# A change to a kernel

A Trainium2 kernel in Tile. Each change is traced through the code before it is run; then its result is given, and at the end why.

## The inputs

From the reference program:

~~~python
D_MODEL = 2048
BATCH = 1
SEQ = 256
DEPTH = 1
MIX_WIDTH = D_MODEL
ATTN_WIDTH = MIX_WIDTH // 2
CONV_WIDTH = MIX_WIDTH - ATTN_WIDTH
HEAD_DIM = 128
N_HEADS = ATTN_WIDTH // HEAD_DIM
CONV_GROUP = 128
N_CONV_GROUPS = CONV_WIDTH // CONV_GROUP
CONV_K = 3
IN_WIDTH = 3 * ATTN_WIDTH + 3 * CONV_WIDTH
MOBA_BLOCK = 256
MOBA_TOPK = 3
Q_CHUNK = 32
D_FF = 5632
FFN_CONV_K = 3
EPS = 1e-6
NEG_INF = -1e30
kernel_name = "hybrid_moba_shortconv_convffn_block"
_drawn_inputs = setup_inputs
def setup_inputs(seed: int = 0) -> dict:
    key = jax.random.key(seed)
    ks = jax.random.split(key, 20)
    f32 = jnp.float32
    nrm = lambda k, shape, s: jax.random.normal(k, shape, f32) * s
    gain = lambda k, shape: 1.0 + 0.02 * jax.random.normal(k, shape, f32)
    return {
        "x": jax.random.normal(ks[0], (BATCH, SEQ, D_MODEL), f32),
        "c": jax.random.normal(ks[1], (BATCH, D_MODEL), f32),
        "w_ada": nrm(ks[2], (DEPTH, D_MODEL, 6 * D_MODEL), 0.5 * D_MODEL ** -0.5),
        "b_ada": nrm(ks[3], (DEPTH, 6 * D_MODEL), 0.02),
        "norm1_g": gain(ks[4], (DEPTH, D_MODEL)),
        "w_in": nrm(ks[5], (DEPTH, D_MODEL, IN_WIDTH), D_MODEL ** -0.5),
        "q_norm_g": gain(ks[6], (DEPTH, HEAD_DIM)),
        "k_norm_g": gain(ks[7], (DEPTH, HEAD_DIM)),
        "conv_w": nrm(ks[8], (DEPTH, CONV_K, CONV_WIDTH), CONV_K ** -0.5),
        "conv_b": nrm(ks[9], (DEPTH, CONV_WIDTH), 0.02),
        "attn_out_g": gain(ks[10], (DEPTH, ATTN_WIDTH)),
        "conv_out_g": gain(ks[11], (DEPTH, CONV_WIDTH)),
        "w_out": nrm(ks[12], (DEPTH, MIX_WIDTH, D_MODEL), MIX_WIDTH ** -0.5),
        "norm2_g": gain(ks[13], (DEPTH, D_MODEL)),
        "w_ffn_up": nrm(ks[14], (DEPTH, D_MODEL, 2 * D_FF), D_MODEL ** -0.5),
        "ffn_conv_w": nrm(ks[15], (DEPTH, FFN_CONV_K, 2 * D_FF), FFN_CONV_K ** -0.5),
        "ffn_conv_b": nrm(ks[16], (DEPTH, 2 * D_FF), 0.02),
        "w_ffn_down": nrm(ks[17], (DEPTH, D_FF, D_MODEL), D_FF ** -0.5),
    }
def setup_inputs(seed=0):
    import zlib
    import numpy as np
    out = dict(_drawn_inputs(seed))
    spreads = {}
    factors = {'norm1_g': 7.366,
     'q_norm_g': 8.0,
     'k_norm_g': 8.0,
     'conv_b': 8.0,
     'attn_out_g': 8.0,
     'conv_out_g': 8.0,
     'norm2_g': 8.0,
     'ffn_conv_b': 8.0}
    for name, (base, spread) in spreads.items():
        noise = np.random.default_rng([zlib.crc32(name.encode()), seed]).standard_normal(out[name].shape)
        drawn = base * np.exp(spread * noise) if base else spread * noise
        out[name] = __import__('jax').numpy.asarray(drawn.astype(out[name].dtype))
    for name, factor in factors.items():
        out[name] = (out[name] * factor).astype(out[name].dtype)
    return out
~~~

## The kernel

This version passes the check below.

~~~python
from contextlib import ExitStack
import concourse.bass as bass
import concourse.tile as tile
from concourse import mybir
from concourse.masks import make_identity
from concourse._compat import with_exitstack
F32 = mybir.dt.float32
F32R = mybir.dt.float32r
AF = mybir.ActivationFunctionType
ALU = mybir.AluOpType
AX = mybir.AxisListType
P = 128
D = 2048
S = 256
NK = D // P
ATT = 1024
HD = 128
NH = 8
DFF = 5632
EPS = 1e-6
SCALE = HD ** -0.5
NEG = -1e30
SH1, SC1, G1, SH2, SC2, G2 = range(6)
@with_exitstack
def tile_block(
    ctx: ExitStack,
    tc: tile.TileContext,
    x, c, w_ada, b_ada, norm1_g, w_in, q_norm_g, k_norm_g, conv_w, conv_b,
    attn_out_g, conv_out_g, w_out, norm2_g, w_up, fcw, fcb, w_down, out,
):
    nc = tc.nc
    mm = nc.tensor.matmul
    act = nc.scalar.activation
    V = nc.vector
    const = ctx.enter_context(tc.tile_pool(name="const", bufs=1))
    sb = ctx.enter_context(tc.tile_pool(name="sb", bufs=1))
    ps = ctx.enter_context(tc.tile_pool(name="ps", bufs=1, space=bass.MemoryType.PSUM))
    ctx.enter_context(tc.manual_schedule())
    def bank(name):
        return ps.tile([P, 512], F32, tag="b", bufs=8, name=name)
    def t2k(name, dt=F32):
        return sb.tile([P, 512], dt, tag="t2k", bufs=N_T2K, name=name)
    def t1k(name, dt=F32):
        return sb.tile([P, 256], dt, tag="t1k", bufs=N_T1K, name=name)
    def small(n, name):
        return sb.tile([P, n], F32, tag="small", bufs=16, name=name, padded_shape=[P, 32])
    N_T2K, N_T1K, N_RAW, N_HL = 52, 8, 4, 3
    def rows(name, srcs):
        n = sum(r for _, r in srcs)
        t = const.tile([n, P], F32, name=name)
        at = 0
        for src, r in srcs:
            nc.scalar.dma_start(t[at:at + r, :], src.rearrange("(r p) -> r p", p=P))
            at += r
        return t, n
    vc, _ = rows("vc", [(c[0], 16)])
    ident = const.tile([P, P], F32, name="ident")
    make_identity(nc, ident)
    ones = const.tile([P, P], F32, name="ones")
    nc.vector.memset(ones, 1.0)
    c32 = const.tile([P, P], F32, name="c32")
    nc.vector.memset(c32, 1.0 / 32.0)
    mask = const.tile([P, 384], F32, name="mask")
    nc.gpsimd.memset(mask, 0.0)
    for a in (0, 256):
        nc.gpsimd.affine_select(out=mask[:, a:a + 128], in_=mask[:, a:a + 128],
                                compare_op=ALU.is_ge, fill=NEG, base=0,
                                pattern=[[-1, 128]], channel_multiplier=1)
    def to_cols(v, n, name):
        p = bank("pv_" + name)
        nc.tensor.transpose(p[:, :n], v[:n, :], ident[:n, :n])
        t = const.tile([P, n], F32, name=name)
        V.tensor_copy(t, p[:, :n])
        return t
    def rsqrt_a(ss, n, scale):
        m, t = small(n, "rsm"), small(n, "rst")
        V.tensor_scalar(m, ss, scale, EPS, op0=ALU.mult, op1=ALU.add)
        act(t, m, AF.Sqrt)
        return m, t
    def rsqrt_b(r, m, t):
        V.reciprocal(out=r, in_=t)
        V.scalar_tensor_tensor(out=t, in0=r, scalar=-0.5, in1=r, op0=ALU.mult, op1=ALU.mult)
        V.tensor_tensor(out=t, in0=t, in1=m, op=ALU.mult)
        V.scalar_tensor_tensor(out=r, in0=t, scalar=1.5, in1=r, op0=ALU.add, op1=ALU.mult)
    def rsqrt(r, ss, n, scale):
        rsqrt_b(r, *rsqrt_a(ss, n, scale))
    pending, ready = [], []
    def want(issue):
        pending.append(issue)
    def load_next():
        if pending:
            t = sb.tile([P, 4, 512], F32, tag="raw", bufs=N_RAW, name="raw")
            pending.pop(0)(t)
            ready.append(t)
    def take():
        t = ready.pop(0)
        return t
    def w_load(w, k0, nk, cols):
        def issue(t):
            if len(cols) == 1:
                a, n = cols[0]
                nc.sync.dma_start(
                    t[:, :nk, :n], w[0, k0 * P:(k0 + nk) * P, a:a + n].rearrange("(k p) f -> p k f", p=P))
            else:
                at = 0
                for a, n in cols:
                    nc.sync.dma_start(
                        t[:, :nk, at:at + n],
                        w[0, k0 * P:(k0 + nk) * P, a:a + n].rearrange("(k p) f -> p k f", p=P))
                    at += n
        return issue
    splits, halfway = [], []
    def split_hi(nk):
        t = take()
        hi = sb.tile([P, 4, 512], F32R, tag="hi", bufs=N_HL, name="hi")
        act(hi[:, :nk], t[:, :nk], AF.Copy)
        halfway.append((t, hi, nk))
    def split_lo():
        t, hi, nk = halfway.pop(0)
        lo = sb.tile([P, 4, 512], F32R, tag="lo", bufs=N_HL, name="lo")
        V.tensor_tensor(out=lo[:, :nk], in0=t[:, :nk], in1=hi[:, :nk].bitcast(F32), op=ALU.subtract)
        splits.append((hi, lo))
        load_next()
    csil = const.tile([P, NK], F32, name="csil")
    crep = const.tile([P, NK, 32], F32, name="crep")
    A1 = const.tile([P, NK], F32, name="A1")
    B1 = const.tile([P, NK], F32, name="B1")
    A2 = const.tile([P, NK], F32, name="A2")
    B2 = const.tile([P, NK], F32, name="B2")
    class Ada:
        def __init__(self, part, c0, pe, n=512):
            self.part, self.c0, self.pe, self.n = part, c0, pe, n
            self.rows = 2048 // n
            self.tiles = NK // self.rows
            self.nch = n // P
            self.acc = None
        def want(self, r):
            a = self.part * D + self.c0 * P
            k0 = r * self.rows
            def issue(t):
                nc.sync.dma_start(self.view(t), w_ada[0, k0 * P:(k0 + self.rows) * P, a:a + self.n]
                                  .rearrange("(k p) f -> p k f", p=P))
            return issue
        def view(self, t):
            return t.rearrange("p a b -> p (a b)").rearrange("p (k f) -> p k f", f=self.n)
        def consume(self, r):
            t = self.view(take())
            if self.pe:
                if r == 0:
                    self.acc = bank(f"ada{self.part}_{self.c0}")[:, :self.n]
                for j in range(self.rows):
                    q = 32 * (j % 4)
                    mm(self.acc[q:q + 32, :], crep[:, self.rows * r + j, :], t[:, j, :],
                       start=(r == 0 and j < 4), stop=(r == self.tiles - 1 and j >= self.rows - 4),
                       tile_position=(0, q))
            else:
                if r == 0:
                    self.acc = t2k(f"ada{self.part}_{self.c0}")[:, :self.n]
                for j in range(self.rows):
                    i = self.rows * r + j
                    if i == 0:
                        V.tensor_scalar(self.acc, t[:, j, :], csil[:, i:i + 1], None, op0=ALU.mult)
                    else:
                        V.scalar_tensor_tensor(out=self.acc, in0=t[:, j, :], scalar=csil[:, i:i + 1],
                                               in1=self.acc, op0=ALU.mult, op1=ALU.add)
            load_next()
        def evac(self):
            if self.pe:
                ev = t2k(f"adae{self.part}_{self.c0}")[:, :self.n]
                act(ev, self.acc, AF.Copy)
                self.acc = ev
            if self.part in (G1, G2):
                self.bias = t2k(f"gb{self.part}_{self.c0}")
                a = self.part * D + self.c0 * P
                nc.sync.dma_start(self.bias, b_ada[0:1, a:a + self.n].to_broadcast([P, self.n]))
        def cols(self):
            m = self.nch
            p = bank(f"adac{self.part}_{self.c0}")
            for k in range(m):
                nc.tensor.transpose(p[:, k * P:(k + 1) * P], self.acc[:, k * P:(k + 1) * P], ident)
            z = small(4, "adaz")[:, :m]
            if self.pe:
                V.tensor_reduce(out=z, in_=p[:, :self.n].rearrange("p (k j r) -> p k j r", j=4, r=32)[:, :, :, 0],
                                axis=AX.X, op=ALU.add)
            else:
                for k in range(m):
                    act(self.acc[:, k * P:(k + 1) * P], p[:, k * P:(k + 1) * P], AF.Copy,
                        accum_out=z[:, k:k + 1])
            b = bcol[:, self.part * NK + self.c0:self.part * NK + self.c0 + m]
            s = slice(self.c0, self.c0 + m)
            if self.part in (SH1, SH2):
                V.tensor_tensor(out=(B1 if self.part == SH1 else B2)[:, s], in0=z, in1=b, op=ALU.add)
            else:
                A, g = (A1, g1n) if self.part == SC1 else (A2, g2n)
                V.scalar_tensor_tensor(out=z, in0=z, scalar=1.0, in1=b, op0=ALU.add, op1=ALU.add)
                V.tensor_tensor(out=A[:, s], in0=z, in1=g[:, s], op=ALU.mult)
        def spread(self):
            p = bank(f"adab{self.part}_{self.c0}")
            mm(p, c32 if self.pe else ones, self.acc, start=True, stop=True)
            V.tensor_tensor(out=self.bias, in0=p, in1=self.bias, op=ALU.add)
            gB[self.part, self.c0 // 4] = self.bias
    gB = {}
    slots, tasks, extra = [], {}, {}
    def at(i, f, *a):
        tasks.setdefault(i, []).append((f, a))
    hT = {}
    pacc = {}
    mainp = {}
    QK = ["q0", "k0", "v0", "q1", "k1", "v1"]
    CV = ["c0", "x0", "g0", "c1", "x1", "g1"]
    COL = {"q0": 0, "q1": 1, "k0": 2, "k1": 3, "v0": 4, "v1": 5, "g0": 6, "g1": 7, "c0": 8, "c1": 9,
           "x0": 10, "x1": 11}
    ORDER = QK + CV
    SLICES = [(0, 4), (4, 10), (10, 16)]
    def halves(v):
        return v[:, :256], v[:, 256:]
    def mm_tok(key, hi, lo, kts, nk, first, last, by_t=False):
        if first:
            mainp[key] = [bank(f"m{key}{t}") for t in range(2)]
        order = [(k, t) for t in range(2) for k in range(nk)] if by_t else [(k, t) for k in range(nk) for t in range(2)]
        for k, t in order:
            o = mainp[key][t]
            a, b = (v[:, t * P:(t + 1) * P] for v in kts[k])
            mm(o, a, hi[:, k], start=(first and k == 0), stop=False)
            mm(o, a, lo[:, k], start=False, stop=False)
            mm(o, b, hi[:, k], start=False, stop=(last and k == nk - 1))
    def evac_in(f, si):
        for t in range(2):
            p = mainp[f, si][t]
            if si == 0:
                pacc[f, t] = t2k(f"pa_{f}{t}")
                act(pacc[f, t], p, AF.Copy)
            else:
                V.tensor_tensor(out=pacc[f, t], in0=p, in1=pacc[f, t], op=ALU.add)
    in_last = {}
    for si, (ka, kb) in enumerate(SLICES):
        for f in ORDER:
            n = 4 if kb - ka == 4 else 3
            for k in range(ka, kb, n):
                first, last = k == ka, k + n == kb
                def go(hi, lo, f=f, si=si, k=k, n=n, first=first, last=last):
                    mm_tok((f, si), hi, lo, [halves(hT[k + j]) for j in range(n)], n, first, last)
                slots.append((w_load(w_in, k, n, [(COL[f] * 512, 512)]), n, go))
            at(len(slots), evac_in, f, si)
            if si == 2:
                in_last[f] = len(slots)
    N_IN = len(slots)
    mixT = {}
    x1, x1T = {}, {}
    ss2 = const.tile([P, 4, 2], F32, name="ss2")
    rAC = {}
    def load_x():
        for t in range(2):
            for f in range(4):
                x1[t, f] = t2k(f"x1_{t}{f}")
                nc.sync.dma_start(x1[t, f], x[0, t * P:(t + 1) * P, f * 512:(f + 1) * 512])
    def evac_a(f):
        for t in range(2):
            y = t2k(f"y{f}{t}")
            V.scalar_tensor_tensor(out=y, in0=mainp["A", f][t], scalar=rAC["A"][:, t:t + 1], in1=gB[G1, f],
                                   op0=ALU.mult, op1=ALU.mult)
            V.tensor_tensor(out=x1[t, f], in0=y, in1=x1[t, f], op=ALU.add)
    def evac_c(f):
        for t in range(2):
            y = t2k(f"z{f}{t}")
            V.scalar_tensor_tensor(out=y, in0=mainp["C", f][t], scalar=rAC["C"][:, t:t + 1], in1=gB[G1, f],
                                   op0=ALU.mult, op1=ALU.mult)
            V.tensor_tensor(out=x1[t, f], in0=y, in1=x1[t, f], op=ALU.add)
    def evac_out(f):
        ys = [t2k(f"y{f}{t}") for t in range(2)]
        for t in range(2):
            act(ys[t], mainp["A", f][t], AF.Copy, scale=rAC["A"][:, t:t + 1])
        for t in range(2):
            y = ys[t]
            V.scalar_tensor_tensor(out=y, in0=mainp["C", f][t], scalar=rAC["C"][:, t:t + 1], in1=y,
                                   op0=ALU.mult, op1=ALU.add)
            V.tensor_tensor(out=y, in0=y, in1=gB[G1, f], op=ALU.mult)
            V.tensor_tensor(out=x1[t, f], in0=y, in1=x1[t, f], op=ALU.add)
    def sq_out(f):
        for t in range(2):
            act(t2k("x1s"), x1[t, f], AF.Square, accum_out=ss2[:, f, t:t + 1])
    def tr_out(f):
        for h in range(2):
            p = bank(f"x1t{f}{h}")
            for k in range(2):
                for t in range(2):
                    nc.tensor.transpose(p[:, k * 256 + t * P:k * 256 + (t + 1) * P],
                                        x1[t, f][:, (2 * h + k) * P:(2 * h + k + 1) * P], ident)
            x1T[f * 2 + h] = t2k(f"x1T{f}{h}")
            act(x1T[f * 2 + h], p, AF.Copy)
    def ss_part():
        V.tensor_reduce(out=ss2[:, 3], in_=ss2[:, :3].rearrange("p f t -> p t f"), axis=AX.X, op=ALU.add)
        V.tensor_scalar(ss2[:, 3], ss2[:, 3], 1.0 / D, EPS, op0=ALU.mult, op1=ALU.add)
        act(small(2, "pre"), ss2[:, 3], AF.Sqrt)
    seq = [(g, part, k) for part, k0 in (("A", 0), ("C", 8)) for k in (k0, k0 + 4) for g in (0, 1)]
    seq += [(g, part, k) for g in (2, 3) for part, k0 in (("A", 0), ("C", 8)) for k in (k0, k0 + 4)]
    for n, (f, part, k) in enumerate(seq):
        def go(hi, lo, part=part, f=f, k=k, tf=n == len(seq) - 1):
            mm_tok((part, f), hi, lo, [halves(mixT[k + j]) for j in range(4)], 4, k % 8 == 0, k % 8 == 4, tf)
        slots.append((w_load(w_out, k, 4, [(f * 512, 512)]), 4, go))
        i = len(slots)
        if f < 3 and k == 12:
            at(i, evac_out, f)
            at(i + 1, sq_out, f)
            at(i + 2, tr_out, f)
        elif f == 3 and k == 4:
            at(i, evac_a, f)
            at(i, ss_part)
    N_OUT = len(slots)
    h2T, gT, zp = {}, {}, {}
    rB = const.tile([P, 256], F32, name="rB")
    def norm2():
        m, q, r = small(2, "n2m"), small(2, "n2q"), small(2, "n2r")
        for t in range(2):
            act(t2k("x1s"), x1[t, 3], AF.Square, accum_out=q[:, t:t + 1])
        V.scalar_tensor_tensor(out=m, in0=q, scalar=1.0 / D, in1=ss2[:, 3], op0=ALU.mult, op1=ALU.add)
        act(q, m, AF.Sqrt)
        rsqrt_b(r, m, q)
        d = t1k("n2d")
        for t in range(2):
            V.tensor_scalar(d[:, t * P:(t + 1) * P], ident, r[:, t:t + 1], None, op0=ALU.mult)
        p = bank("n2b")
        mm(p[:, :256], ones, d, start=True, stop=True)
        V.tensor_copy(rB, p[:, :256])
    def h2_chunks(ks):
        ts = {}
        for n in range(len(ks) + 1):
            if n < len(ks):
                k = ks[n]
                xt = x1T[k // 2][:, (k % 2) * 256:(k % 2) * 256 + 256]
                t = ts[k] = t1k("h2f")
                V.scalar_tensor_tensor(out=t, in0=xt, scalar=A2[:, k:k + 1], in1=rB, op0=ALU.mult, op1=ALU.mult)
                h2T[k] = t2k(f"h2_{k}", F32R)
                act(h2T[k][:, :256], t, AF.Identity, bias=B2[:, k:k + 1])
            if n:
                k = ks[n - 1]
                V.scalar_tensor_tensor(out=h2T[k][:, 256:], in0=ts[k], scalar=B2[:, k:k + 1],
                                       in1=h2T[k][:, :256].bitcast(F32), op0=ALU.add, op1=ALU.subtract)
    at(N_OUT, evac_c, 3)
    at(N_OUT, norm2)
    at(N_OUT, h2_chunks, range(8))
    at(N_OUT + 1, tr_out, 3)
    ub, uy = {}, {}
    def up_sum(grp):
        new = grp not in ub
        c = [t2k(f"ub{grp}") for _ in range(2)]
        for ft in range(4):
            act(c[ft // 2][:, (ft % 2) * 256:(ft % 2) * 256 + 256], zp[grp][ft][:, 256:], AF.Copy)
        for ft in range(4):
            d = c[ft // 2][:, (ft % 2) * 256:(ft % 2) * 256 + 256]
            V.tensor_tensor(out=d, in0=zp[grp][ft][:, :256], in1=d, op=ALU.add)
        if new:
            ub[grp] = c
        else:
            for a, b in zip(ub[grp], c):
                V.tensor_tensor(out=a, in0=a, in1=b, op=ALU.add)
        del zp[grp]
    def up_conv(grp):
        uy[grp] = [t2k(f"uy{grp}") for _ in range(2)]
        for w in range(2):
            for j in range(2):
                i = w * 44 + 2 * grp + j
                b, y = (v[w][:, j * 256:(j + 1) * 256] for v in (ub[grp], uy[grp]))
                act(y, b, AF.Identity, bias=fcols[3][:, i:i + 1], scale=fcols[2][:, i:i + 1])
        for w in range(2):
            for j in range(2):
                i = w * 44 + 2 * grp + j
                b, y = (v[w][:, j * 256:(j + 1) * 256] for v in (ub[grp], uy[grp]))
                V.scalar_tensor_tensor(out=y[:, 1:], in0=b[:, :255], scalar=fcols[1][:, i:i + 1], in1=y[:, 1:],
                                       op0=ALU.mult, op1=ALU.add)
                V.scalar_tensor_tensor(out=y[:, 2:], in0=b[:, :254], scalar=fcols[0][:, i:i + 1], in1=y[:, 2:],
                                       op0=ALU.mult, op1=ALU.add)
        del ub[grp]
        act(uy[grp][0], uy[grp][0], AF.Silu)
    def up_gate(grp):
        g, u = uy.pop(grp)
        V.tensor_tensor(out=g, in0=g, in1=u, op=ALU.mult)
        hi, lo = t2k(f"gh{grp}", F32R), t2k(f"gl{grp}", F32R)
        act(hi, g, AF.Copy)
        V.tensor_tensor(out=lo, in0=g, in1=hi.bitcast(F32), op=ALU.subtract)
        for j in range(2):
            gT[2 * grp + j] = (hi[:, j * 256:(j + 1) * 256], lo[:, j * 256:(j + 1) * 256])
    dacc = {}
    def evac_down(seg, f):
        for t in range(2):
            p = mainp["D", seg, f][t]
            if seg == 0:
                dacc[t, f] = t2k(f"da{t}{f}")
                act(dacc[t, f], p, AF.Copy)
            elif seg < len(SEGS) - 1:
                V.tensor_tensor(out=dacc[t, f], in0=p, in1=dacc[t, f], op=ALU.add)
            else:
                y = t2k(f"d{f}{t}")
                V.tensor_tensor(out=y, in0=p, in1=gB[G2, f], op=ALU.mult)
                V.tensor_tensor(out=y, in0=y, in1=x1[t, f], op=ALU.add)
                nc.sync.dma_start(out[0, t * P:(t + 1) * P, f * 512:(f + 1) * 512], y)
    def gate_down(f):
        for t in range(2):
            V.tensor_tensor(out=dacc[t, f], in0=dacc[t, f], in1=gB[G2, f], op=ALU.mult)
            V.tensor_tensor(out=x1[t, f], in0=dacc[t, f], in1=x1[t, f], op=ALU.add)
    SEGS = [(0, 8), (8, 13), (13, 18), (18, 22)]
    for seg, (ga, gb_) in enumerate(SEGS):
        for ks in ([(0, 8), (8, 16)] if seg == 0 else [(0, 16)]):
            if ks == (8, 16):
                UP_2 = len(slots)
            for grp in range(ga, gb_):
                for k in range(ks[0], ks[1], 4):
                    def go(hi, lo, grp=grp, k=k, ks=ks):
                        if k == ks[0]:
                            zp[grp] = [bank(f"z{grp}_{ft}") for ft in range(4)]
                        for j in range(4):
                            xt = h2T[k + j]
                            first, last = k + j == ks[0], k + j == ks[1] - 1
                            for ft in range(4):
                                o = zp[grp][ft]
                                wh, wl = hi[:, j, ft * P:(ft + 1) * P], lo[:, j, ft * P:(ft + 1) * P]
                                if last:
                                    mm(o[:, :256], wl, xt[:, :256], start=False, stop=False)
                                mm(o, wh, xt, start=first, stop=last)
                                if not last:
                                    mm(o[:, :256], wl, xt[:, :256], start=False, stop=False)
                    slots.append((w_load(w_up, k, 4, [(grp * 256, 256), (DFF + grp * 256, 256)]), 4, go))
                at(len(slots), up_sum, grp)
                if ks[1] == 16:
                    d = grp // 2 if seg == 0 else 0
                    at(len(slots) + 1 + d, up_conv, grp)
                    at(len(slots) + 2 + d, up_gate, grp)
        ka, kb = 2 * ga, 2 * gb_
        if seg == len(SEGS) - 1:
            for f in range(4):
                at(len(slots) - 8 + 2 * f, gate_down, f)
        if seg == 1:
            UP_3 = len(slots)
        cuts = {16: (4, 4, 4, 4), 10: (4, 3, 3), 8: (3, 3, 2)}[kb - ka]
        parts = []
        for f in range(0, 4, 2):
            k = ka
            for n in cuts:
                parts += [(f, k, n), (f + 1, k, n)]
                k += n
        for f, k, n in parts:
            def go(hi, lo, seg=seg, f=f, k=k, n=n, ka=ka, kb=kb):
                mm_tok(("D", seg, f), hi, lo, [gT[k + j] for j in range(n)], n, k == ka, k + n == kb)
            slots.append((w_load(w_down, k, n, [(f * 512, 512)]), n, go))
            if k + n == kb:
                at(len(slots), evac_down, seg, f)
    def over(a, b, groups):
        n, total = 0, sum(g.tiles for g in groups)
        for g in groups:
            for r in range(g.tiles):
                s = a + n * (b - a) // total
                extra.setdefault(s, []).append((g, r))
                n += 1
            at(s + 1, g.evac)
            at(s + 2, g.spread if g.part in (G1, G2) else g.cols)
            if g.part in (SH1, SH2):
                ks = range(g.c0, g.c0 + g.nch)
                if g.part == SH1:
                    at(s + 3, h_chunks, ks)
                elif g.c0 >= 8:
                    at(s + 3, h2_chunks, ks)
    ada_init = [Ada(SC1, 0, True), Ada(SH1, 0, True)]
    def h_chunks(ks):
        ts = {}
        for n in range(len(ks) + 1):
            if n < len(ks):
                k = ks[n]
                xt = xnT[k // 2][:, (k % 2) * 256:(k % 2) * 256 + 256]
                t = ts[k] = t1k("hf")
                V.tensor_scalar(t, xt, A1[:, k:k + 1], B1[:, k:k + 1], op0=ALU.mult, op1=ALU.add)
                hT[k] = t2k(f"h{k}", F32R)
                act(hT[k][:, :256], t, AF.Copy)
            if n:
                k = ks[n - 1]
                V.tensor_tensor(out=hT[k][:, 256:], in0=ts[k], in1=hT[k][:, :256].bitcast(F32), op=ALU.subtract)
    over(0, 10, [Ada(SC1, 4, True), Ada(SH1, 4, False), Ada(SC1, 8, True, 256), Ada(SH1, 8, False, 256)])
    over(10, 31, [Ada(SC1, 10, False, 256), Ada(SH1, 10, False, 256), Ada(SC1, 12, False), Ada(SH1, 12, False)])
    over(31, 60, [Ada(G1, 0, False), Ada(G1, 4, True), Ada(G1, 8, True), Ada(G1, 12, True),
                  Ada(SC2, 0, True), Ada(SH2, 0, True)])
    over(60, 73, [Ada(SC2, 4, False), Ada(SH2, 4, False), Ada(SC2, 8, True)])
    over(N_OUT - 2, UP_2 - 4, [Ada(SH2, 8, True), Ada(SC2, 12, True), Ada(SH2, 12, True)])
    over(UP_3, UP_3 + 32, [Ada(G2, 4 * i, False) for i in range(4)])
    ssq = const.tile([P, 32], F32, name="ssq")
    rqk = const.tile([P, 32], F32, name="rqk")
    ssA = const.tile([P, 2], F32, name="ssA")
    def col(which, t, h):
        return (h // 4) * 16 + (0 if which == "q" else 8) + t * 4 + h % 4
    def qk_stat(f):
        which, half = f[0], int(f[1])
        for t in range(2):
            y = t2k("sqj")
            for j in range(4):
                i = col(which, t, 4 * half + j)
                act(y[:, j * P:(j + 1) * P], pacc[f, t][:, j * P:(j + 1) * P], AF.Square,
                    accum_out=ssq[:, i:i + 1])
    def qk_rs(half):
        return ssq[:, 16 * half:16 * half + 16], rqk[:, 16 * half:16 * half + 16]
    rs = {}
    def qk_root(half):
        rs[half] = rsqrt_a(qk_rs(half)[0], 16, 1.0 / HD)
    def qk_norm(half):
        rsqrt_b(qk_rs(half)[1], *rs[half])
        for w in "qk":
            for t in range(2):
                i = col(w, t, 4 * half)
                p3 = pacc[f"{w}{half}", t].rearrange("p (h d) -> p h d", d=HD)
                V.tensor_tensor(out=p3, in0=p3, in1=rqk[:, i:i + 4].unsqueeze(2).to_broadcast([P, 4, HD]),
                                op=ALU.mult)
    att = {}
    def att_t(h):
        p = bank(f"at{h}")
        for i, w in enumerate("qk"):
            for t in range(2):
                nc.tensor.transpose(p[:, i * 256 + t * P:i * 256 + (t + 1) * P],
                                    pacc[f"{w}{h // 4}", t][:, (h % 4) * P:(h % 4 + 1) * P], ident)
        qT, kT = t1k("qT"), t1k("kT")
        act(qT, p[:, :256], AF.Copy, scale=gq)
        V.tensor_scalar(kT, p[:, 256:], gk, None, op0=ALU.mult)
        att[h] = [qT, kT]
    def att_s(h):
        qT, kT = att[h]
        p = bank(f"as{h}")
        mm(p[:, :128], qT[:, :128], kT[:, :128], start=True, stop=True)
        mm(p[:, 128:384], qT[:, 128:], kT, start=True, stop=True)
        s = t2k("s")[:, :384]
        V.tensor_tensor(out=s, in0=p[:, :384], in1=mask, op=ALU.add)
        m, z = small(2, "m"), small(2, "z")
        V.reduce_max(out=m[:, 0:1], in_=s[:, :128], axis=AX.X)
        V.reduce_max(out=m[:, 1:2], in_=s[:, 128:], axis=AX.X)
        V.tensor_scalar(m, m, -SCALE, None, op0=ALU.mult)
        act(s[:, :128], s[:, :128], AF.Exp, bias=m[:, 0:1], scale=SCALE, accum_out=z[:, 0:1])
        act(s[:, 128:], s[:, 128:], AF.Exp, bias=m[:, 1:2], scale=SCALE, accum_out=z[:, 1:2])
        att[h] = s, z
    def att_n(h):
        s, z = att[h]
        r = small(2, "r")
        V.reciprocal(out=r, in_=z)
        V.tensor_scalar(s[:, :128], s[:, :128], r[:, 0:1], None, op0=ALU.mult)
        V.tensor_scalar(s[:, 128:], s[:, 128:], r[:, 1:2], None, op0=ALU.mult)
        att[h] = s
    def att_p(h):
        s = att[h]
        p = bank(f"ap{h}")
        for j in range(3):
            nc.tensor.transpose(p[:, j * P:(j + 1) * P], s[:, j * P:(j + 1) * P], ident)
        pt = t2k("pt")[:, :384]
        act(pt, p[:, :384], AF.Copy)
        att[h] = pt
    def mix_tile(k, src, gcol):
        mixT[k] = t2k(f"mix{k}", F32R)
        act(mixT[k][:, :256], src, AF.Copy, scale=gcol)
        q = t1k("sq")
        act(q, src, AF.Square)
        V.scalar_tensor_tensor(out=mixT[k][:, 256:], in0=src, scalar=gcol,
                               in1=mixT[k][:, :256].bitcast(F32), op0=ALU.mult, op1=ALU.subtract)
        return q
    def att_o(h):
        pt = att[h]
        p = bank(f"ao{h}")
        v = [pacc[f"v{h // 4}", t][:, (h % 4) * P:(h % 4 + 1) * P] for t in range(2)]
        mm(p[:, :256], v[0], pt[:, :256], start=True, stop=False)
        mm(p[:, 128:256], v[1], pt[:, 256:], start=False, stop=True)
        att[h] = (p, mix_tile(h, p[:, :256], gA[:, h:h + 1]))
    def att_q(h):
        p, q = att.pop(h)
        for t in range(2):
            mm(p[:, 256 + t:257 + t], q[:, t * P:(t + 1) * P], ones[:, 0:1], start=True, stop=True)
        if h == 0:
            V.tensor_copy(ssA, p[:, 256:258])
        else:
            V.tensor_tensor(out=ssA, in0=p[:, 256:258], in1=ssA, op=ALU.add)
    def out_norm(w, s):
        r = const.tile([P, 2], F32, name="r" + w)
        rsqrt(r, s, 2, 1.0 / ATT)
        rAC[w] = r
    for half in range(2):
        for w in "qk":
            at(in_last[f"{w}{half}"], qk_stat, f"{w}{half}")
        at(in_last[f"k{half}"] + 1, qk_root, half)
        at(in_last[f"k{half}"] + 2, qk_norm, half)
        s0 = in_last[f"v{half}"] + 2
        for j in range(4):
            h = 4 * half + j
            for i, f in enumerate((att_t, att_s, att_n, att_p, att_o, att_q)):
                at(s0 + 3 * j // 2 + i, f, h)
    at(s0 + 10, out_norm, "A", ssA)
    ssC = const.tile([P, 2], F32, name="ssC")
    cv, cq = {}, {}
    def conv_p(half):
        for t in range(2):
            a, b = pacc[f"c{half}", t], pacc[f"x{half}", t]
            V.tensor_tensor(out=a, in0=a, in1=b, op=ALU.mult)
    def tr_tok(f, h):
        p = bank(f"tr{f}{h}")
        for k in range(2):
            for t in range(2):
                nc.tensor.transpose(p[:, k * 256 + t * P:k * 256 + (t + 1) * P],
                                    pacc[f, t][:, (2 * h + k) * P:(2 * h + k + 1) * P], ident)
        return p
    def conv_c(half, h):
        p = tr_tok(f"c{half}", h)
        for k in range(2):
            i = 4 * half + 2 * h + k
            s = p[:, k * 256:(k + 1) * 256]
            y = t1k("cv")
            act(y, s, AF.Identity, bias=cb[:, i:i + 1], scale=cw[2][:, i:i + 1])
            V.scalar_tensor_tensor(out=y[:, 1:], in0=s[:, :255], scalar=cw[1][:, i:i + 1], in1=y[:, 1:],
                                   op0=ALU.mult, op1=ALU.add)
            V.scalar_tensor_tensor(out=y[:, 2:], in0=s[:, :254], scalar=cw[0][:, i:i + 1], in1=y[:, 2:],
                                   op0=ALU.mult, op1=ALU.add)
            cv[i] = y
    def conv_g(half, h):
        p = tr_tok(f"g{half}", h)
        for k in range(2):
            y = cv[4 * half + 2 * h + k]
            V.tensor_tensor(out=y, in0=p[:, k * 256:(k + 1) * 256], in1=y, op=ALU.mult)
    def conv_m(half, h):
        for k in range(2):
            i = 4 * half + 2 * h + k
            cq[i] = mix_tile(8 + i, cv.pop(i), gC[:, i:i + 1])
    def conv_q(half):
        p = bank(f"cq{half}")
        for j in range(4):
            q = cq.pop(4 * half + j)
            for t in range(2):
                mm(p[:, t * 4 + j:t * 4 + j + 1], q[:, t * P:(t + 1) * P], ones[:, 0:1], start=True, stop=True)
        r = small(2, "cqs")
        V.tensor_reduce(out=r, in_=p[:, :8].rearrange("p (t j) -> p t j", t=2), axis=AX.X, op=ALU.add)
        if half == 0:
            V.tensor_copy(ssC, r)
        else:
            V.tensor_tensor(out=ssC, in0=r, in1=ssC, op=ALU.add)
    for half in range(2):
        s = in_last[f"x{half}"]
        at(s, conv_p, half)
        at(s + 1, conv_c, half, 0)
        at(s + 2, conv_c, half, 1)
        s = in_last[f"g{half}"]
        at(s + 1, conv_g, half, 0)
        at(s + 2, conv_g, half, 1)
        at(s + 2, conv_m, half, 0)
        at(s + 3, conv_m, half, 1)
        at(s + 4, conv_q, half)
    at(N_IN + 5, out_norm, "C", ssC)
    at(N_IN + 2, load_x)
    LA = 2
    consume = []
    steps = [("a", g, r) for g in ada_init for r in range(g.tiles)]
    consume += steps[:-1] + [("w", 0), steps[-1], ("w", 1)]
    for i in range(len(slots)):
        if i + LA < len(slots):
            consume.append(("w", i + LA))
        consume += [("a", g, r) for g, r in extra.get(i, [])]
    for e in consume:
        want(slots[e[1]][0] if e[0] == "w" else e[1].want(e[2]))
    load_next()
    load_next()
    xr = []
    for t in range(2):
        r = sb.tile([P, 4, 512], F32, tag="hi", bufs=N_HL, name="xr").rearrange("p a b -> p (a b)")
        nc.sync.dma_start(r, x[0, t * P:(t + 1) * P, :])
        xr.append(r)
    load_next()
    load_next()
    ccol = to_cols(vc, 16, "ccol")
    act(csil, ccol, AF.Silu)
    v1, n1 = rows("v1", [(norm1_g[0], 16), (norm2_g[0], 16), (conv_w[0, 0], 8), (conv_w[0, 1], 8),
                         (conv_w[0, 2], 8), (conv_b[0], 8), (attn_out_g[0], 8), (conv_out_g[0], 8),
                         (q_norm_g[0], 1), (k_norm_g[0], 1)])
    v2, n2 = rows("v2", [(b_ada[0], 96)])
    V.tensor_copy(crep, csil.unsqueeze(2).to_broadcast([P, NK, 32]))
    for _, g, r in steps[:4]:
        g.consume(r)
    v1c = to_cols(v1, n1, "v1c")
    bcol = to_cols(v2, n2, "bcol")
    g1n, g2n = v1c[:, 0:16], v1c[:, 16:32]
    cw = [v1c[:, 32 + 8 * k:40 + 8 * k] for k in range(3)]
    cb, gA, gC = v1c[:, 56:64], v1c[:, 64:72], v1c[:, 72:80]
    gq, gk = v1c[:, 80:81], v1c[:, 81:82]
    s = small(8, "n1s")
    junk = [t2k("j1") for _ in range(4)]
    for t in range(2):
        for j in range(4):
            act(junk[j], xr[t][:, j * 512:(j + 1) * 512], AF.Square, accum_out=s[:, 4 * t + j:4 * t + j + 1])
    s2 = small(2, "n1t")
    V.tensor_reduce(out=s2, in_=s.rearrange("p (t j) -> p t j", t=2), axis=AX.X, op=ALU.add)
    r1 = small(2, "n1r")
    rsqrt(r1, s2, 2, 1.0 / D)
    for t in range(2):
        V.tensor_scalar(xr[t], xr[t], r1[:, t:t + 1], None, op0=ALU.mult)
    for _, g, r in steps[4:6]:
        g.consume(r)
    xnT = {}
    for j in range(8):
        p = bank(f"xn{j}")
        for k in range(2):
            for t in range(2):
                nc.tensor.transpose(p[:, k * 256 + t * P:k * 256 + (t + 1) * P],
                                    xr[t][:, (2 * j + k) * P:(2 * j + k + 1) * P], ident)
        xnT[j] = t2k(f"xnT{j}")
        act(xnT[j], p, AF.Copy)
    for _, g, r in steps[6:-1]:
        g.consume(r)
    split_hi(slots[0][1])
    split_lo()
    steps[-1][1].consume(steps[-1][2])
    for g in ada_init:
        g.evac()
    for g in ada_init:
        g.cols()
    h_chunks(range(4))
    split_hi(slots[1][1])
    split_lo()
    vf = [rows(f"vf{k}", [(src, 88)])[0] for k, src in
          enumerate((fcw[0, 0], fcw[0, 1], fcw[0, 2], fcb[0]))]
    fcols = []
    def ffn_cols():
        for k, v in enumerate(vf):
            fcols.append(to_cols(v, 88, f"fc{k}"))
    at(6, ffn_cols)
    for i in range(len(slots)):
        if i + LA < len(slots):
            split_hi(slots[i + LA][1])
        for f, a in tasks.pop(i, []):
            f(*a)
        if i + LA < len(slots):
            split_lo()
        hi, lo = splits.pop(0)
        slots[i][2](hi, lo)
        for g, r in extra.get(i, []):
            g.consume(r)
    for i in sorted(tasks):
        for f, a in tasks[i]:
            f(*a)
_INS = ['x', 'c', 'w_ada', 'b_ada', 'norm1_g', 'w_in', 'q_norm_g', 'k_norm_g', 'conv_w', 'conv_b',
        'attn_out_g', 'conv_out_g', 'w_out', 'norm2_g', 'w_ffn_up', 'ffn_conv_w', 'ffn_conv_b',
        'w_ffn_down']
_OUTS = [((1, 256, 2048), 'float32')]
def kernel(**inputs):
    import numpy as _np
    import concourse.bacc as _bacc
    import concourse.tile as _tile
    from concourse import mybir as _mybir
    from concourse.bass_utils import run_bass_kernel_spmd as _run
    nc = _bacc.Bacc("TRN2", target_bir_lowering=False, num_devices=1)
    arrays, args = {}, []
    for name in _INS:
        a = _np.ascontiguousarray(inputs[name])
        arrays[f"in_{name}_dram"] = a
        args.append(nc.dram_tensor(f"in_{name}_dram", a.shape, _mybir.dt.from_np(a.dtype), kind="ExternalInput").ap())
    for i, (shape, dtype) in enumerate(_OUTS):
        dt = _mybir.dt.from_np(_np.dtype(dtype))
        args.append(nc.dram_tensor(f"out_{i}_dram", shape, dt, kind="ExternalOutput").ap())
    with _tile.TileContext(nc) as tc:
        tile_block(tc, *args)
    r = _run(nc, [arrays], core_ids=[0])
    got = tuple(r.results[0][f"out_{i}_dram"] for i in range(len(_OUTS)))
    return got[0]
~~~

## The check

Each version is built for the chip and then run in the instruction-level simulator with its race detector on. The run must end, and the outputs must be finite and agree with the reference within bounds. A version can fail by a data race, a semaphore race, a deadlock, NaN or inf, wrong values, a read of memory that it has not written, or a refusal by the build. The simulator fills memory that was never written with NaN and refuses most reads of bytes that still belong to an earlier tile. Tile gives a tile its slot at its first write; tiles of one tag take their slots in the order in which the code first writes them, while other ready work may be reordered; a deadlock over slots is found when the kernel is built.

## Change 1, to the kernel above

~~~diff
--- before.py
+++ after.py
@@ -408,17 +408,19 @@
                     def go(hi, lo, grp=grp, k=k, ks=ks):
                         if k == ks[0]:
                             zp[grp] = [bank(f"z{grp}_{ft}") for ft in range(4)]
-                        for j in range(4):
+                        order = [(j, ft) for ft in range(4) for j in range(4)]
+                        if grp == 0:
+                            order.sort()
+                        for j, ft in order:
                             xt = h2T[k + j]
                             first, last = k + j == ks[0], k + j == ks[1] - 1
-                            for ft in range(4):
-                                o = zp[grp][ft]
-                                wh, wl = hi[:, j, ft * P:(ft + 1) * P], lo[:, j, ft * P:(ft + 1) * P]
-                                if last:
-                                    mm(o[:, :256], wl, xt[:, :256], start=False, stop=False)
-                                mm(o, wh, xt, start=first, stop=last)
-                                if not last:
-                                    mm(o[:, :256], wl, xt[:, :256], start=False, stop=False)
+                            o = zp[grp][ft]
+                            wh, wl = hi[:, j, ft * P:(ft + 1) * P], lo[:, j, ft * P:(ft + 1) * P]
+                            if last:
+                                mm(o[:, :256], wl, xt[:, :256], start=False, stop=False)
+                            mm(o, wh, xt, start=first, stop=last)
+                            if not last:
+                                mm(o[:, :256], wl, xt[:, :256], start=False, stop=False)
                     slots.append((w_load(w_up, k, 4, [(grp * 256, 256), (DFF + grp * 256, 256)]), 4, go))
                 at(len(slots), up_sum, grp)
                 if ks[1] == 16:
@@ -444,13 +446,17 @@
             slots.append((w_load(w_down, k, n, [(f * 512, 512)]), n, go))
             if k + n == kb:
                 at(len(slots), evac_down, seg, f)
-    def over(a, b, groups):
+    def over(a, b, groups, weave=False):
         n, total = 0, sum(g.tiles for g in groups)
-        for g in groups:
-            for r in range(g.tiles):
-                s = a + n * (b - a) // total
-                extra.setdefault(s, []).append((g, r))
-                n += 1
+        todo = [(r / g.tiles, i, g, r) for i, g in enumerate(groups) for r in range(g.tiles)]
+        if weave:
+            todo.sort(key=lambda e: e[:2])
+        for _, i, g, r in todo:
+            s = a + n * (b - a) // total
+            extra.setdefault(s, []).append((g, r))
+            n += 1
+            if r < g.tiles - 1:
+                continue
             at(s + 1, g.evac)
             at(s + 2, g.spread if g.part in (G1, G2) else g.cols)
             if g.part in (SH1, SH2):
@@ -475,9 +481,9 @@
                 V.tensor_tensor(out=hT[k][:, 256:], in0=ts[k], in1=hT[k][:, :256].bitcast(F32), op=ALU.subtract)
     over(0, 10, [Ada(SC1, 4, True), Ada(SH1, 4, False), Ada(SC1, 8, True, 256), Ada(SH1, 8, False, 256)])
     over(10, 31, [Ada(SC1, 10, False, 256), Ada(SH1, 10, False, 256), Ada(SC1, 12, False), Ada(SH1, 12, False)])
-    over(31, 60, [Ada(G1, 0, False), Ada(G1, 4, True), Ada(G1, 8, True), Ada(G1, 12, True),
-                  Ada(SC2, 0, True), Ada(SH2, 0, True)])
-    over(60, 73, [Ada(SC2, 4, False), Ada(SH2, 4, False), Ada(SC2, 8, True)])
+    over(31, 36, [Ada(G1, 0, False), Ada(G1, 4, True)])
+    over(36, 60, [Ada(G1, 8, True), Ada(G1, 12, True), Ada(SC2, 0, True), Ada(SH2, 0, True), Ada(SC2, 4, True)])
+    over(60, 73, [Ada(SH2, 4, False), Ada(SC2, 8, True)])
     over(N_OUT - 2, UP_2 - 4, [Ada(SH2, 8, True), Ada(SC2, 12, True), Ada(SH2, 12, True)])
     over(UP_3, UP_3 + 32, [Ada(G2, 4 * i, False) for i in range(4)])
     ssq = const.tile([P, 32], F32, name="ssq")
~~~

### Trace

1. The diff, hunk by hunk.
 - Up-projection `go`: the loop becomes ft-major, except that `grp == 0` sorts back to j-major. It touches the four `zp[grp]` banks, `hi`, `lo` and `h2T`.
 - `over`: one flattened `todo` list, a `weave` flag, and `continue` until a group's last tile. It touches `extra` and `tasks`.
 - Calls: `over(31, 60)` is split into `over(31, 36)` and `over(36, 60)`. `Ada(SC2, 4)` moves to the latter and becomes PE. `over(60, 73)` keeps `SH2,4` (VectorE) and `SC2,8` (PE). It touches the raw order, tag `t2k` (52) and tag `b` (8 banks).

2. Up loop: does the new order break accumulation? For `ft=0`, j runs 0..3. With k=0, j=0 gives `first` true, so `mm(o, wh, xt, start=first...)` covers 512 columns and the lo product then adds on 256. `ft=1` starts its own bank. A `first_mm` clears only its own bank and written quadrants, as the Trainium skill's PSUM page states, so the four groups stay apart. In the last `go`, j=3 puts lo before the stopping hi product, as before. Banks are still first written in order ft=0,1,2,3. For group 0, `order.sort()` on (j, ft) restores the old order exactly. This hunk is sound.

3. `over`: no call passes `weave=True`, so `todo` keeps group order and r order. For a 4-tile group, r=0,1,2 reach `continue`. r=3 goes on to `at(s + 1, g.evac)` with the last `s`, the same value the old code used. `i` and `r / g.tiles` matter only to the sort. This hunk changes nothing by itself.

4. Raw order: are loads still taken as they were requested? `consume` lists `("w", i+LA)` and then `extra[i]`. The main loop calls `split_hi`, then the slot's work, then `g.consume(r)` over the same list. Each take is followed by one `load_next`, after the tile's last read. Two extras in slot 31 follow the same pattern. The order holds.

5. Slot numbers. The input slices give 12 + 24 + 24 slots, so `N_IN`=60. `seq` adds 16 (60..75), so `N_OUT`=76.
 - `over(31,36)`, 8 tiles: s = 31,31,32,32 for G1,0 and 33,34,34,35 for G1,4. Evacs fall at 33 and 36.
 - `over(36,60)`, 20 tiles: s = 36+n*24//20. G1,8 ends at 39, G1,12 at 44, SC2,0 at 49, SH2,0 at 54 and SC2,4 at 58. Their evacs fall at 40, 45, 50, 55 and 59.
 - Each next PE group's r=0 comes no earlier than the end of the slot whose tasks evacuate the previous one (36, 40, 45, 50, 55). One ada bank is live at a time.

6. `t2k` at the earlier gate tiles: slot 33 holds hT 4..15 (12), pacc (24) and G1,0's acc and bias (2), near 38 of 52. At slot 50 there are hT (6), pacc (20 or fewer), a few mixT, four gates and temporaries, under 45. No shortage arises here.

7. SC2,4 on PE: `cols` reads four quadrants through the j=4, r=32 view with n=512 and writes `A2[:, 4:8]` at slot 60. The first reader is `h2_chunks(range(8))` at 76. SH2,4's `B2[:, 4:8]` is also scheduled before 76. As far as values go, the producers precede the readers.

8. Banks in slots 60..67. `seq` begins (0,A,0), (1,A,0), (0,A,4), (1,A,4), (0,C,8), (1,C,8), (0,C,12), (1,C,12), at slots 60 through 67. `mm_tok` creates two banks when `k % 8 == 0`:
 - slot 60: A,0, total 2
 - slot 61: A,1, total 4
 - slot 64: C,0, total 6
 - slot 65: C,1, total 8

 The first release is `evac_out(0)`. It is registered by `at(i, evac_out, f)` after the k=12 slot of f=0 is appended, so i=67. For f=1 it is 68. From the `go` of slot 65 until the tasks of slot 67, all eight `b` banks are held.

9. Does any ada bank fall in that window? `over(60,73)` now has 4+4=8 tiles, with s = 60+n*13//8:
 - n=0..3 gives 60, 61, 63, 64 for SH2,4
 - n=4..7 gives 66, 68, 69, 71 for SC2,8

 SH2,4 gets evac at 65 and `cols` at 66. `cols` runs `p = bank(...)` and then `nc.tensor.transpose(p[:, ...], self.acc...)`. The tasks of slot 66 come before `slots[66][2](hi, lo)`, so this is a ninth bank with eight held.
 With 12 tiles the earlier code had s=63 for SC2,4's last tile, so its cols ran in the tasks of 65, before C,1 was created (7 banks). SH2,4's last tile was at 67, with cols at 69, after both evacuations. SC2,8's r=0 was at 68, also after them. The window was empty before and is not now.

10. Can a held bank be released before that transpose? A,0 and C,0 are read by `evac_out(0)`: its ScalarE copies of A,0 are written behind those of `cols`, which wait for that transpose, and its VectorE products need C,0 complete. C,0's last products are (0,C,12) in slot 66's `go`, written after the transpose on TensorE. C,1 needs slot 67; the ScalarE copies of A,1, in `evac_out(1)`, are also written behind those of `cols`. The Trainium skill's PSUM page has matmuls start and complete in program order, and a transpose is a matmul. The kernel enters `tc.manual_schedule()`, whose body is not printed; taken as written order, the transpose waits for a bank that only later TensorE work, or ScalarE work behind the copies of `cols`, can free. That is a cycle.

11. SC2,8's r=0, consumed at the end of slot 66, also asks for a bank while eight are held. It comes after C,0's last product, so an evacuation could free one. It is the lesser concern; step 9 is met first.

12. Other causes: gate tiles are spread at 34, 37, 41 and 46, long before `evac_out` at 67. No new dtype or operand form appears, since SC2,4 uses the path of SC2,0.

13. Weighing: the reordered loop and the `over` rewrite are sound. The retimed `SH2,4` cols at slot 66 needs a ninth PSUM bank, and its slot cannot come free in written order. The forecast is a deadlock over slots, found at build. The remaining doubt is whether the scheduler might move slot 66's products ahead of the blocked transpose.

Verdict before the run: it deadlocks (chance of passing: 5 in 100).

### Result

The version deadlocked.

~~~text
DeadlockException: Deadlock detected!
Tile adac3_4_3375 (needed by I-3376, InstMatmult from kernel.py::180) is waiting for a slot of tag 'b' of pool 'ps' (bufs=8); all of that tag's slots are held by m('A', 0)0_3095, m('A', 0)1_3096, m('A', 1)0_3141, m('A', 1)1_3142, m('C', 0)0_3300, m('C', 0)1_3301, m('C', 1)0_3347, m('C', 1)1_3348.
Tile raw_3388 (needed by I-3389, InstDMACopy from kernel.py::141) is waiting for a slot of tag 'raw' (without tag= or offset=, a tile's tag is its name) of pool 'sb' (bufs=4); all of that tag's slots are held by raw_3280, raw_3298, raw_3330, raw_3345.
If the tiles on a line above must be live at the same time, raise bufs= for their tag or give some of them another tag.
  line 760, in kernel: with _tile.TileContext(nc) as tc:
~~~

## Trying a fix

Steps 9 and 10 found this fault: adac3_4 is the bank of part 3, SH2,4, and the eight holders are the A and C banks of columns 0 and 1. The raw line follows from that stall. Both later groups must avoid slots 65 and 66.

~~~diff
--- before.py
+++ after.py
@@ -484,5 +484,5 @@
     over(31, 36, [Ada(G1, 0, False), Ada(G1, 4, True)])
     over(36, 60, [Ada(G1, 8, True), Ada(G1, 12, True), Ada(SC2, 0, True), Ada(SH2, 0, True), Ada(SC2, 4, True)])
-    over(60, 73, [Ada(SH2, 4, False), Ada(SC2, 8, True)])
+    over(64, 72, [Ada(SH2, 4, False), Ada(SC2, 8, True)])
     over(N_OUT - 2, UP_2 - 4, [Ada(SH2, 8, True), Ada(SC2, 12, True), Ada(SH2, 12, True)])
     over(UP_3, UP_3 + 32, [Ada(G2, 4 * i, False) for i in range(4)])
~~~

Eight tiles over eight slots put SH2,4 at 64 to 67, with cols at 69, and SC2,8 at 68 to 71, with cols at 73. These are the slots of the passing version, all bank requests after both evacuations and before 76. The gates stay early and SC2,4 stays on PE. The remaining risk is a hidden shortage in slots 31 to 60, where one ada accumulator, two main banks and short attention banks stay under eight. Chance of passing: 91 in 100.

The patched version passed the check.

The run confirms that moving the two groups clears the deadlock; that retiming was its one hunk, and the version was not run on a chip. "Both later groups must avoid slots 65 and 66" is false: `SH2,4` still has tiles there, without banks; its `cols` could run in the tasks of 65. The patch cures the fault, giving up `SH2,4` tiles in slots 60 to 63. Splitting the call, with `over(60, 64, ...)` for `SH2,4`, is untested.

## Why change 1 failed

The rule, from the code and the message: a tile of tag `b` waits for one of `bufs=8`, and at least one slot must come free without waiting, directly or through another engine, for the waiting instruction or for work queued behind it. Before the change nothing but the slot numbers kept this: twelve tiles in `over(60, 73)` put one `cols` ahead of the second C pair and the next after both evacuations.

On a chip. The build stops while the instructions are being ordered, so no program exists and nothing reaches a chip.

The trace in hindsight. The forecast was right. Steps 8 to 10 decided it, and their slot numbers hold when recounted.

Step 10 rested on `tc.manual_schedule()`, whose body is not printed; the message settles that the transpose was not moved behind the products, which was step 13's doubt. Step 11's bank for `SC2,8` at the end of slot 66 was never reached; the patched version opens it at the end of slot 68, after both evacuations. Step 5's "One ada bank is live at a time" is false: only the accumulators take turns. `spread` and `cols` take a further bank at `s + 2`, as in the tasks of slot 41, where the accumulator of `G1,12` is already live; no wait arose there. Step 6's "under 45" was an estimate; the message names no `t2k` wait, and the patched version passed.

To carry over. When a change retimes a task that takes a PSUM bank in a hand-ordered kernel, list the banks held at its new slot. If all are held, check that one can be released without waiting for the task or for work queued behind it on any engine that it stalls. Dropping a group from an evenly spaced list shifts the groups that remain.
